# A change to a kernel

A Trainium2 kernel in raw Bass. Each change is traced through the code before it is run; then its result is given, and at the end why.

## The inputs

From the reference program:

~~~python
D_MODEL = 2048
BATCH = 1
SEQ = 256
DEPTH = 1
GRID_W = 64
CTX_LEN = 256
N_MIXERS = 3
N_MOD = 6
MLP_HIDDEN = 4 * D_MODEL
NORM_EPS = 1e-6
FNET_GROUPS = 8
FNET_GROUP_DIM = D_MODEL // FNET_GROUPS
HGRN_EXPAND = 128
HGRN_HEADS = D_MODEL // HGRN_EXPAND
HGRN_DK = HGRN_EXPAND
HGRN_DV = D_MODEL // HGRN_HEADS
HGRN_F = HGRN_HEADS * HGRN_DK
HGRN_CHUNK = 16
DIFF_HEAD_DIM = 128
DIFF_HEADS = D_MODEL // (2 * DIFF_HEAD_DIM)
DIFF_V_DIM = 2 * DIFF_HEAD_DIM
Q_BLOCK = 128
ROPE_BASE = 10000.0
F32 = jnp.float32
CHUNK = 64
HEAD_DIM = 128
N_HEADS_SB = 8
N_HEADS_FOX = 8
W_SB = N_HEADS_SB * HEAD_DIM
W_FOX = N_HEADS_FOX * HEAD_DIM
MIX_WIDTH = W_SB + W_FOX
IN_COLS = 3 * W_SB + 3 * W_FOX + N_HEADS_FOX
D_FF = 4 * D_MODEL
EPS = 1e-6
_drawn_inputs = setup_inputs
def setup_inputs(seed=0):
    out = dict(first_inputs(seed))
    for name, value in second_inputs(seed + 1).items():
        if name != "x":
            out[name + "_2"] = value
    return out
def setup_inputs(seed=0):
    import zlib
    import numpy as np
    out = dict(_drawn_inputs(seed))
    spreads = {}
    factors = {'b_mod': 3.573}
    for name, (base, spread) in spreads.items():
        noise = np.random.default_rng([zlib.crc32(name.encode()), seed]).standard_normal(out[name].shape)
        drawn = base * np.exp(spread * noise) if base else spread * noise
        out[name] = __import__('jax').numpy.asarray(drawn.astype(out[name].dtype))
    for name, factor in factors.items():
        out[name] = (out[name] * factor).astype(out[name].dtype)
    return out
~~~

## The kernel

This version passes the check below. Parts that the changes do not touch are left out, as marked.

~~~python
from collections import defaultdict
from contextlib import ExitStack, contextmanager
import numpy as np
import concourse.bass as bass
from concourse import mybir
P = 128
SEQ = 256
D = 2048
TT = SEQ // P
KT = D // P
CW = 512
NC = D // CW
HALVES = KT // 2
LEAD = 4
RAW = 4
QUARTERS = 4
HD = 128
HEADS = 8
GH = 4
GROUPS = 4
EPS = 1e-6
GROUP_DIM = 256
FG = D // GROUP_DIM
MASKED = -1e30
C_ID, C_GE, C_LE, C_ONE, C_SB, C_FOX = 0, 128, 256, 384, 512, 896
# ... lines 26 to 36 stand in the diff
SLOTS = {5: (("z", 0),), 7: (("z", 1), ("mid", 0)), 10: (("z", 2), ("mid", 1), ("out", 0)),
         13: (("z", 3), ("mid", 2), ("out", 1)), 15: (("mid", 3), ("out", 2)), 18: (("out", 3),),
         21: (("turn", 0),), 23: (("turn", 1),)}
# ... lines 40 to 45 left out
class Tally:
# ... lines 47 to 49 left out
    def at(self, name, d=0):
        v = self.c[name] + d
        per = self.per.get(name, 0)
# ... lines 53 to 58 stand in the diff
        return v if self.q is None or per == 0 else self.q * per + (v - self.start * per)
    @contextmanager
    def loop(self, eng, start, stop, **per):
        before = dict(self.c)
        with eng.Fori(start, stop) as q:
            self.q, self.start, self.per = q, start, per
            yield q
        self.q, self.start, self.per = None, 0, {}
        for name in set(self.c) | set(per):
            one = self.c[name] - before.get(name, 0)
            assert one == per.get(name, 0), (name, one)
            self.c[name] = before.get(name, 0) + one * (stop - start)
def in_column(g, r):
    kind, part = divmod(g, 2)
    return kind * 3 * HEADS * HD + r * HEADS * HD + part * CW
def program(nc, x, c_in, w_mod, b_mod, norm_g, w_mlp_in, w_mlp_out, fnet_w, g_attn, w_in, b_f,
# ... lines 75 to 81 left out
    with ctx:
        def sb(name, shape, dtype=f32):
            return ctx.enter_context(nc.sbuf_tensor(name, shape, dtype))
        def sem(name):
            return ctx.enter_context(nc.semaphore(name))
        raw = sb("raw", [P, RAW, 4 * CW])
# ... lines 88 to 95 left out
        scr = sb("scr", [P, 2 * D])
# ... lines 97 to 101 left out
        cols = sb("cols", [P, V_ALL])
        silu_t = sb("silu_t", [P, 2 * KT])
        silu_c = sb("silu_c", [P, KT])
        mcol = sb("mcol", [P, 4 * KT])
        scale1 = sb("scale1", [P, KT])
        scale2 = sb("scale2", [P, KT])
        shift1 = sb("shift1", [P, KT])
# ... lines 109 to 126 left out
        ps = ctx.enter_context(nc.psum_tensor("ps", [P, 8, CW], f32))
        def lin(n):
            return ps[:, 2 * (n % 2):2 * (n % 2) + 2, :]
        def side(b):
            return ps[:, 4 + b, :]
        ident = cst[:, C_ID:C_ID + P]
# ... lines 133 to 139 stand in the diff
                return grow[:, g * D // 2:(g + 1) * D // 2].rearrange("p (d n) -> p d n", d=2)
            return acc[:, :, (g - 2) * CW:(g - 1) * CW]
        gated_last = scr[:, 0:TT * CW].rearrange("p (t n) -> p t n", t=TT)
        relu = scr[:, 0:TT * CW].rearrange("p (t n) -> p t n", t=TT)
        hidden = scr[:, TT * CW:2 * TT * CW].rearrange("p (t n) -> p t n", t=TT)
        tables = extra[:, :].rearrange("p (t n) -> p t n", t=2)
# ... lines 146 to 150 left out
        heads = scr[:, TT * CW:2 * TT * CW].rearrange("p (t n) -> p t n", t=TT)
        normed = scr[:, 2 * TT * CW:3 * TT * CW].rearrange("p (t n) -> p t n", t=TT)
        sel = scr[0:HEADS, 3 * TT * CW:4 * TT * CW].rearrange("p (h n) -> p h n", h=HEADS)
        zs = extra[:, 0:768].rearrange("p (b n) -> p b n", b=2)
# ... lines 155 to 161 stand in the diff
        x_in, cst_in, dft_in, vec_in = sem("x_in"), sem("cst_in"), sem("dft_in"), sem("vec_in")
# ... lines 163 to 169 stand in the diff
        part_summed, part_read, part_cols = sem("part_summed"), sem("part_read"), sem("part_cols")
        squared = sem("squared")
        ms_ready, sd_ready, rstd_ready = sem("ms_ready"), sem("sd_ready"), sem("rstd_ready")
        yn_ready, rstd_q_ready = sem("yn_ready"), sem("rstd_q_ready")
        seq_done, seq_taken = sem("seq_done"), sem("seq_taken")
        scaled, dft_done = sem("scaled"), sem("dft_done")
        dft_high, dft_low = sem("dft_high"), sem("dft_low")
# ... lines 177 to 200 left out
        @block.sync
        def _(eng):
# ... lines 203 to 210 stand in the diff
                eng.dma_start(dst, src).then_inc(raw_loaded[slot], 16)
                t.add("raw")
# ... lines 213 to 239 stand in the diff
                    chunk(w1, j * 4 * P, q * D + step * CW)
                else:
# ... lines 242 to 247 stand in the diff
                        mlp_chunk(w_mlp_in, w_mlp_out, q, pos + 2)
# ... lines 249 to 255 stand in the diff
                for j in range(2):
                    if q < QUARTERS - 1:
                        chunk(w_mlp_in, j * 4 * P, (q + 1) * D)
# ... lines 259 to 276 left out
            for part in range(2):
                piece = slice(part * D // 2, (part + 1) * D // 2)
                for tt, ready in ((1, final_second), (0, final_first)):
                    eng.wait_ge(ready, part + 1)
                    eng.dma_start(outv[:, tt, piece], acc[:, tt, piece]).then_inc(out_done, 16)
            eng.wait_ge(out_done, 16 * 4)
        @block.gpsimd
# ... lines 284 to 293 stand in the diff
            eng.wait_ge(x_updated, TT * NC)
            eng.dma_start(grow[:, :], norm_g[3:4, :].broadcast_to([P, D])).then_inc(grow_in, 16)
# ... lines 296 to 303 left out
            eng.wait_ge(mod_read, 6)
# ... lines 305 to 307 left out
            eng.dma_start(grow[:, :], g_final.broadcast_to([P, D])).then_inc(grow_in, 16)
        @block.tensor
        def _(eng):
            t = Tally()
            def half(n, hh, high, low):
                slot = t.c["half"] % LEAD
                if t.c["half"] % 2 == 0:
                    t.add("chunk")
# ... lines 316 to 322 stand in the diff
                        wh = w_high[:, slot, kk * CW:(kk + 1) * CW]
                        wl = w_low[:, slot, kk * CW:(kk + 1) * CW]
                        ah = high[:, k, tt * P:(tt + 1) * P]
                        al = low[:, k, tt * P:(tt + 1) * P]
                        dst = lin(n)[:, tt, :]
                        eng.matmul(dst, ah, wh, start=(k == 0), stop=False)
                        eng.matmul(dst, ah, wl, start=False, stop=False)
# ... lines 330 to 352 stand in the diff
                for j in range(NC):
                    last = eng.matmul(side(j), ones, mod_acc(v)[:, j * CW:(j + 1) * CW], start=True, stop=True)
                last.then_inc(mod_read, 1)
                t.add("mod_cols")
# ... lines 357 to 360 left out
            def norm_turn(first, stop):
                for i in range(first, stop):
                    j, tt = divmod(i, TT)
                    t.add("norm")
                    eng.wait_ge(xn_ready, t.c["norm"])
                    turn(ps[:, TURN_BANKS[i], :], acc[:, tt, j * CW:(j + 1) * CW]).then_inc(n_posed, 1)
# ... lines 367 to 385 left out
            def mlp(start, stop, mods=(), mods_read=0):
# ... lines 387 to 394 left out
                with t.loop(eng, start, stop, half=64, chunk=32, raw=32 + len(mods), summed=NC, up=NC, t=2 * NC):
                    for c in range(NC):
                        if c < 2:
                            eng.wait_ge(summed, t.at("summed", c - 1))
                        else:
                            eng.wait_ge(up_taken, t.at("up", -1))
                        step(c, c, h_high, h_low, h_ready if c == 0 else lambda hh: None)
                        t.add("up")
                    for c in range(NC):
                        if c < 2:
                            eng.wait_ge(up_taken, t.at("up", c - 1))
                        else:
                            eng.wait_ge(summed, t.at("summed", -1))
                        def hidden_ready(hh):
                            if c == 0 and hh % 2 == 0:
                                eng.wait_ge(t_low, t.at("t", hh + 2 - 2 * NC) if hh < 6 else t.at("t", 0))
                        step(NC + c, c, u_high, u_low, hidden_ready)
                        t.add("summed")
            eng.wait_ge(vec_in, 16 * 8)
            eng.transpose(side(0)[:, 0:V_ALL], junk[0:V_ALL, 0:P], cst[0:V_ALL, C_ID:C_ID + V_ALL])\
               .then_inc(vec_turned, 1)
            eng.wait_ge(cst_in, 16)
            eng.wait_ge(yn_ready, TT)
            eng.wait_ge(dft_in, 16)
            def over_sequence(g):
                for d in range(2):
                    k = 2 * g + d
                    for tt in range(TT):
# ... lines 423 to 442 stand in the diff
                        eng.matmul(dst, tables[:, d, e * P:(e + 1) * P], seq_dft(g)[:, d, 0:SEQ],
                                   start=(d == 0), stop=False)
# ... lines 445 to 470 stand in the diff
                    eng.wait_ge(part_cols, i - 3)
# ... lines 472 to 479 stand in the diff
                for i in range(first, stop):
                    eng.wait_ge(x_updated, TT * NC + i + 1)
                    plain_turn(i, i + 1)
            turn_updated(0, 4)
            def forget_logits():
                eng.wait_ge(f_low, 1)
                for k in range(KT):
                    piece = slice(k * HEADS, (k + 1) * HEADS)
# ... lines 488 to 498 left out
            def forget_sums():
# ... lines 500 to 504 left out
                col = side(3)[:, SEQ:SEQ + 2 * HEADS]
# ... lines 506 to 508 left out
            def scores(g, i):
# ... lines 510 to 514 left out
                bank = side(1)
# ... lines 516 to 530 left out
            def middle(g, i):
# ... lines 532 to 535 left out
                bank = side(2)
# ... lines 537 to 630 left out
        def _(eng):
            t = Tally()
            def link(ins):
                ins.then_inc(act_link, 1)
                t.add("link")
                eng.wait_ge(act_link, t.at("link", 0))
# ... lines 637 to 665 left out
            def scale_turned(i, scale, shift):
# ... lines 667 to 671 left out
                for b in range(4):
# ... lines 673 to 677 left out
                    else:
                        last = eng.activation(dst, src, ACT.Identity, scale=scale[:, k:k + 1],
                                              bias=shift[:, k:k + 1])
# ... lines 681 to 723 left out
            eng.dma_start(extra[:, :].rearrange("p (t n) -> p t n", t=TT), dft.rearrange("(t p) n -> p t n", p=P))\
               .then_inc(dft_in, 16)
            eng.wait_ge(vec_ready, 1)
            eng.activation(silu_t[:, 0:KT], cols[:, V_C:V_C + KT], ACT.Exp, scale=-1.0).then_inc(silu_exp, 1)
# ... lines 728 to 733 left out
            for tt in range(TT):
                eng.activation(acc[:, tt, :], xs[:, tt, :], ACT.Copy, scale=rstd[:, tt:tt + 1])\
                   .then_inc(yn_ready, 1)
            for g in range(SEQ_AHEAD):
                eng.wait_ge(seq_done, g + 1 if g < SEQ_AHEAD - 1 else g + 2)
                for d in range(2):
# ... lines 740 to 747 stand in the diff
                for d in range(2):
                    k = 2 * g + d
# ... lines 750 to 773 stand in the diff
                if y < NC * HALVES - LEAD:
                    fnet_high()
                if y % HALVES == 7:
# ... lines 777 to 783 stand in the diff
            eng.wait_ge(mod_cols, 4)
            for i in range(TT * NC):
                if i % 2 == 0:
                    eng.wait_ge(part_cols, i // 2 + 1) if i < 6 else eng.wait_ge(mod_cols, 5)
# ... lines 788 to 798 left out
            def take_qkv(n):
# ... lines 800 to 802 left out
                if r < 2:
# ... lines 804 to 807 left out
                    dst, scale = stage, rstd_q if r == 0 else rstd
                else:
                    if g >= 2:
                        eng.wait_ge(o_ready, GH * (g - 1))
                    dst, scale = vv[:, g % 2, :, :], rstd
# ... lines 813 to 823 left out
            def score_logs(g, i):
# ... lines 825 to 832 left out
                else:
                    eng.wait_ge(mid_in, n + 1)
                    for tt, (a, b) in enumerate(((0, P), (P, 384))):
                        last = eng.activation(e[:, a:b], z[:, a:b], ACT.Exp,
                                              bias=negmax[:, tt * GH + i:tt * GH + i + 1],
# ... lines 838 to 905 left out
            for part in range(2):
                piece = acc[:, 0, part * D // 2:(part + 1) * D // 2]
                eng.activation(piece, piece, ACT.Copy, scale=rstd[:, 0:1]).then_inc(final_first, 1)
        @block.vector
        def _(eng):
            t = Tally()
            def link(ins):
                ins.then_inc(vec_link, 1)
                t.add("link")
                eng.wait_ge(vec_link, t.at("link", 0))
            def low_part():
                h = t.c["low"]
                slot = t.c["raw"] % RAW
                piece = slice((h % 2) * 2 * CW, (h % 2 + 1) * 2 * CW)
                eng.wait_ge(high_ready, t.at("low", 1))
                eng.tensor_tensor(w_low[:, h % LEAD, :], raw[:, slot, piece], w_high[:, h % LEAD, :].bitcast(f32),
                                  ALU.subtract).then_inc(raw_used if h % 2 else low_first, 1)
                t.add("low")
                if h % 2:
                    t.add("raw")
            def mod_tile(v, kk):
# ... lines 927 to 948 stand in the diff
                for j in range(NC):
                    piece = grow[:, j * CW:(j + 1) * CW]
                    ins = eng.tensor_tensor(piece, side(j), piece, ALU.mult)
                return ins
            def mean_square():
# ... lines 954 to 956 left out
                eng.tensor_scalar(ms[:, :], ms[:, :], 1.0 / D, EPS, ALU.mult, ALU.add).then_inc(ms_ready, 1)
            def invert():
                eng.wait_ge(sd_ready, t.c["root"])
                eng.reciprocal(rstd[:, :], sd[:, :]).then_inc(rstd_ready, 1)
                eng.wait_ge(rstd_ready, t.c["root"])
            def gate(c, dst=None):
                if dst is None:
                    eng.wait_ge(squared, t.c["squared"])
                else:
                    eng.wait_ge(summed, t.c["summed"])
                piece = acc[:, :, c * CW:(c + 1) * CW]
                row = grow[:, c * CW:(c + 1) * CW].unsqueeze(1).to_broadcast([P, TT, CW])
                eng.tensor_tensor(piece if dst is None else dst, piece, row, ALU.mult).then_inc(gated, 1)
                t.add("gated")
            def update(i, last=None):
                j, tt = divmod(i, TT)
                src = acc[:, tt, j * CW:(j + 1) * CW] if last is None or j < NC - 1 else last[:, tt, :]
                piece = xs[:, tt, j * CW:(j + 1) * CW]
                if i == 0:
                    eng.wait_ge(gated, t.c["gated"])
                eng.scalar_tensor_tensor(out=piece, in0=src, scalar=rstd[:, tt:tt + 1],
                                         in1=piece, op0=ALU.mult, op1=ALU.add).then_inc(x_updated, 1)
                t.add("squared")
                t.add("updated")
            def normalize(i):
                j, tt = divmod(i, TT)
                piece = slice(j * CW, (j + 1) * CW)
                if i == 0 and t.c["updated"]:
                    eng.wait_ge(x_updated, t.c["updated"])
                eng.tensor_scalar(acc[:, tt, piece], xs[:, tt, piece], rstd[:, tt:tt + 1], None, ALU.mult)\
                   .then_inc(xn_ready, 1)
            def split_h(i):
                j, tt = divmod(i, TT)
                t.add("norm")
                src = turned[:, i % 2, :].rearrange("p (b n) -> p b n", b=4)
                high = h_high[:, 4 * j:4 * j + 4, tt * P:(tt + 1) * P]
# ... lines 993 to 997 left out
            def add_step(target, n, c):
                eng.wait_ge(half_used, t.at("done", 0))
                piece = (acc if target is None else target)[:, :, c * CW:(c + 1) * CW]
                if target is None:
                    eng.tensor_copy(piece, lin(n)).then_inc(summed, 1)
                else:
                    eng.tensor_tensor(piece, lin(n), piece, ALU.add).then_inc(summed, 1)
                t.add("summed")
                t.add("squared", TT)
            def gain(c):
                eng.wait_ge(summed, t.at("summed", 0))
# ... lines 1009 to 1011 left out
            def mlp_body(target, q=0, mods=(), ahead=True, after=None, last=None):
                for y in range(64):
                    if y % HALVES == 7:
                        t.add("done", 8)
                        if y // HALVES >= NC:
                            add_step(target, y // HALVES, y // HALVES - NC)
                    if y == 63 and last is not None:
                        last()
# ... lines 1020 to 1026 stand in the diff
                        t.add("t")
                        eng.wait_ge(t_high, t.at("t", 0))
                        high = u_high[:, 4 * (c - 1):4 * c, tt * P:(tt + 1) * P]
                        eng.tensor_tensor(u_low[:, 4 * (c - 1):4 * c, tt * P:(tt + 1) * P],
                                          side(0).rearrange("p (b n) -> p b n", b=4), high.bitcast(f32),
                                          ALU.subtract).then_inc(t_low, 1)
                    if after is not None and hh == 1 and c > NC:
                        after(c - 1 - NC)
            eng.wait_ge(vec_turned, 1)
            eng.tensor_copy(cols[:, :], side(0)[:, 0:V_ALL]).then_inc(vec_ready, 1)
            eng.wait_ge(silu_exp, 1)
# ... lines 1038 to 1140 stand in the diff
                split_h(i)
                if i % 2:
                    low_part()
            eng.wait_ge(acc_init[5], 16)
            eng.wait_ge(acc_zero, 1)
# ... lines 1146 to 1152 stand in the diff
            mlp_body(acc, after=gate, last=lambda: gate(NC - 1, gated_last))
            mean_square()
            invert()
# ... lines 1156 to 1172 left out
            def forget_logit():
                eng.wait_ge(f_turned, 1)
                for tt in range(TT):
                    s = slice(tt * HEADS, (tt + 1) * HEADS)
                    last = eng.scalar_tensor_tensor(out=fl[:, s], in0=side(3)[:, s], scalar=rstd[:, tt:tt + 1],
# ... lines 1178 to 1187 left out
            def turned_qk(n, tt):
# ... lines 1189 to 1191 left out
                dst = (qT, kT)[r][:, g % 2, :, tt * P:(tt + 1) * P]
                eng.tensor_copy(dst, side(0).rearrange("p (h n) -> p h n", h=GH)).then_inc(a_turned, 1)
            def mask_scores(g, i):
# ... lines 1195 to 1204 left out
                for tt, (a, b) in enumerate(((0, P), (P, 384))):
                    last = eng.scalar_tensor_tensor(
# ... lines 1207 to 1334 left out
def kernel(x, c, ctx, c_ctx, w_mod, b_mod, norm_g, w_mlp_in, w_mlp_out, fnet_w_out, hgrn_w_in, hgrn_lb,
# ... lines 1336 to 1350 left out
    for name, a in given:
        arrays[f"in_{name}"] = a
        args.append(nc.dram_tensor(f"in_{name}", a.shape, mybir.dt.from_np(a.dtype), kind="ExternalInput").ap())
    args.append(nc.dram_tensor("out_x", (SEQ, D), mybir.dt.float32, kind="ExternalOutput").ap())
# ... lines 1355 to 1357 left out
~~~

## The check

Each version is built for the chip and then run in the instruction-level simulator with its race detector on. The run must end, and the outputs must be finite and agree with the reference within bounds. A version can fail by a data race, a semaphore race, a deadlock, NaN or inf, wrong values, a read of memory that it has not written, or a refusal by the build. The simulator fills memory that was never written with NaN and refuses most reads of bytes that still belong to an earlier tile.

## Change 1, to the kernel above

~~~diff
--- before.py
+++ after.py
@@ -26,11 +26,32 @@
 C_ALL = 1280
 V_C, V_G0, V_G2, V_GA, V_GM, V_GO = (KT * i for i in range(6))
 V_ALL = 6 * KT
-GATE_AHEAD = 15
-FNET_AFTER = range(2, 14)
 SEQ_AHEAD = 5
-GATE_ROWS = 10
-SHIFT_AT = GATE_AHEAD + len(FNET_AFTER) - KT
+GATE_ROWS = 9
+SC1, SH1, G1, SH2, SC2, G2, FNET = range(7)
+MOD_COLUMNS = (1, 0, 2, 3, 4, 5)
+EARLY_SHIFT = (1, 3, 6, 10, 14)
+BEHIND_CHUNK = (1, 1, 2, 1)
+FRONT = []
+for n in range(2 * KT):
+    early = sum(e < n for e in EARLY_SHIFT)
+    if n in EARLY_SHIFT:
+        FRONT.append((SH1, early))
+    elif n - early < KT:
+        FRONT.append((SC1, n - early))
+    else:
+        FRONT.append((SH1, n - KT))
+LATER = [(unit, kk) for unit in (G1, SH2, SC2) for kk in range(KT)]
+FRONT += [LATER.pop(0) for _ in range(2)]
+for ch in range(4 * NC):
+    FRONT.append((FNET, ch))
+    FRONT += [LATER.pop(0) for _ in range(BEHIND_CHUNK[ch % 4])]
+FRONT += LATER
+AT = {piece: n for n, piece in enumerate(FRONT)}
+ON_PE = sorted([AT[SH1, kk] for kk in range(len(EARLY_SHIFT))] + [AT[SH2, kk] for kk in (3, 5, 9, 12, 14)] +
+               [AT[SC2, kk] for kk in (0, 2, 4, 6, 8, 10, 12, 15)])
+SCALE_BANKS = (6, 7, 2, 3)
+SHIFT_BANK = 5
 MOD_AFTER = (2, 5, 8, 11, 14, 18, 22, 26)
 MOD_LOOPS = KT // len(MOD_AFTER)
 TURN_BANKS = (0, 1, 4, 5, 6, 7, 2, 3)
@@ -53,6 +74,9 @@
         return v if self.q is None or per == 0 else self.q * per + (v - self.start * per)
     def add(self, name, k=1):
         self.c[name] += k
+    def used(self, d=0):
+        n = self.c["raw"] + d
+        return self.at("raw", d - sum(p < n for p in ON_PE))
     def arrived(self):
         v = 16 * (self.c["raw"] // RAW + 1)
         per = 16 * (self.per.get("raw", 0) // RAW)
@@ -133,7 +157,7 @@
         ones = cst[:, C_ONE:C_ONE + P]
         h_high, h_low = h_both[:, :, 0, :], h_both[:, :, 1, :]
         def mod_acc(v):
-            return scr[:, 0:D] if v in (1, 3) else scr[:, D:2 * D]
+            return scr[:, 0:D] if v % 2 == 0 else scr[:, D:2 * D]
         def seq_dft(g):
             g %= SEQ_AHEAD
             if g < 2:
@@ -155,7 +179,7 @@
         ew = extra[:, 768:1536].rearrange("p (b n) -> p b n", b=2)
         negc = sb("negc", [HEADS, SEQ])
         raw_loaded = [sem(f"raw_loaded{i}") for i in range(RAW)]
-        raw_used = sem("raw_used")
+        raw_used, raw_used_pe = sem("raw_used"), sem("raw_used_pe")
         high_ready = sem("high_ready")
         low_first = sem("low_first")
         half_used = sem("half_used")
@@ -163,7 +187,8 @@
         grow_in, mask_in, sel_in = sem("grow_in"), sem("mask_in"), sem("sel_in")
         vec_turned, vec_ready = sem("vec_turned"), sem("vec_ready")
         act_link, vec_link, pool_link = sem("act_link"), sem("vec_link"), sem("pool_link")
-        silu_exp = sem("silu_exp")
+        silu_exp, silu_ready = sem("silu_exp"), sem("silu_ready")
+        shift_turned, shift_added = sem("shift_turned"), sem("shift_added")
         acc_init = [sem(f"acc_init{v}") for v in range(6)]
         mod_read = sem("mod_read")
         mod_cols = sem("mod_cols")
@@ -203,8 +228,11 @@
             t = Tally()
             def load(src, shape=None):
                 slot = t.c["raw"] % RAW
-                if t.c["raw"] >= RAW or t.q is not None:
-                    eng.wait_ge(raw_used, t.at("raw", 1 - RAW))
+                before = t.c["raw"] - RAW
+                if before in ON_PE:
+                    eng.wait_ge(raw_used_pe, ON_PE.index(before) + 1)
+                elif before >= 0 or t.q is not None:
+                    eng.wait_ge(raw_used, t.used(1 - RAW))
                 dst = raw[:, slot, :]
                 if shape is not None:
                     dst = dst.rearrange("p (k n) -> p k n", k=4)
@@ -213,27 +241,15 @@
             def chunk(w, row, col):
                 load(w[bass.ds(row, 4 * P), bass.ds(col, CW)].rearrange("(k p) n -> p k n", p=P), 4)
             def mod_tile(unit, kk):
-                load(w_mod[bass.ds(kk * P, P), unit * D:(unit + 1) * D])
-            for i in range(RAW):
-                if i == 2:
+                column = MOD_COLUMNS[unit] * D
+                load(w_mod[bass.ds(kk * P, P), column:column + D])
+            for n, (unit, k) in enumerate(FRONT):
+                if n == 2:
                     eng.wait_ge(vec_in, 16 * 8)
-                mod_tile(0, i)
-            for unit in range(2):
-                with t.loop(eng, 1 if unit == 0 else 0, KT // RAW, raw=RAW) as q:
-                    for i in range(RAW):
-                        mod_tile(unit, q * RAW + i)
-            for kk in range(GATE_AHEAD):
-                mod_tile(2, kk)
-            behind = [(2, kk) for kk in range(GATE_AHEAD, KT)] + [(3, kk) for kk in range(SHIFT_AT)]
-            for ch in range(4 * NC):
-                chunk(fnet_w, ch % 4 * 4 * P, ch // 4 * CW)
-                if ch in FNET_AFTER:
-                    mod_tile(*behind[ch - FNET_AFTER[0]])
-            for kk in range(SHIFT_AT, KT):
-                mod_tile(3, kk)
-            with t.loop(eng, 0, KT // RAW, raw=RAW) as q:
-                for i in range(RAW):
-                    mod_tile(4, q * RAW + i)
+                if unit == FNET:
+                    chunk(fnet_w, k % 4 * 4 * P, k // 4 * CW)
+                else:
+                    mod_tile(unit, k)
             def mlp_chunk(w1, w2, q, ch):
                 step, j = divmod(ch, 4)
                 if step < NC:
@@ -242,6 +258,7 @@
                     chunk(w2, q * D + j * 4 * P, (step - NC) * CW)
             chunk(w_mlp_in, 0, 0)
             chunk(w_mlp_in, 4 * P, 0)
+            eng.wait_ge(raw_used_pe, len(ON_PE))
             with t.loop(eng, 0, MOD_LOOPS, raw=32 + len(MOD_AFTER)) as q:
                 for pos in range(32):
                     if pos < 30:
@@ -249,7 +266,7 @@
                     else:
                         chunk(w_mlp_in, (pos - 30) * 4 * P, (q + 1) * D)
                     if pos in MOD_AFTER:
-                        mod_tile(5, q * len(MOD_AFTER) + MOD_AFTER.index(pos))
+                        mod_tile(G2, q * len(MOD_AFTER) + MOD_AFTER.index(pos))
             for q in range(MOD_LOOPS, QUARTERS):
                 for ch in range(2, 32):
                     mlp_chunk(w_mlp_in, w_mlp_out, q, ch)
@@ -284,10 +301,11 @@
         def _(eng):
             for v in range(6):
                 if v >= 2:
-                    eng.wait_ge(mod_read, v if v == 5 else v - 1)
+                    eng.wait_ge(mod_read, v - 1)
                 eng.memset(mod_acc(v), 0.0).then_inc(pool_link, 1)
                 eng.wait_ge(pool_link, v + 1)
-                eng.dma_start(mod_acc(v)[0:1, :], b_mod[0:1, v * D:(v + 1) * D]).then_inc(acc_init[v], 16)
+                eng.dma_start(mod_acc(v)[0:1, :], b_mod[0:1, MOD_COLUMNS[v] * D:(MOD_COLUMNS[v] + 1) * D])\
+                   .then_inc(acc_init[v], 16)
                 if v == 3:
                     eng.wait_ge(dft_done, FG)
                     eng.dma_start(grow[:, :], norm_g[1:2, :].broadcast_to([P, D])).then_inc(grow_in, 16)
@@ -316,7 +334,7 @@
                     eng.wait_ge(low_first, t.at("chunk", 0))
                 else:
                     t.add("raw")
-                    eng.wait_ge(raw_used, t.at("raw", 0))
+                    eng.wait_ge(raw_used, t.used())
                 for tt in range(TT):
                     for kk in range(2):
                         k = 2 * hh + kk
@@ -330,23 +348,49 @@
                         last = eng.matmul(dst, al, wh, start=False, stop=(k == KT - 1))
                 last.then_inc(half_used, 1)
                 t.add("half")
-            def sum_partitions_to_columns(v, place):
-                if place:
-                    eng.wait_ge(mod_cols, t.c["mod_cols"])
+            def last_read(unit, kk=KT - 1):
+                t.c["raw"] = AT[unit, kk] + 1
+                eng.wait_ge(raw_used, t.used())
+            def column_step(dst, weights, column, start, stop):
+                return eng.matmul(dst, weights, column, start=start, stop=stop, skip_group_check=True)
+            def mod_tile(unit, kk, bank):
+                n = AT[unit, kk]
+                eng.wait_ge(raw_loaded[n % RAW], 16 * (n // RAW + 1))
                 for j in range(KT):
-                    last = eng.matmul(ps[:, 3, place * KT + j:place * KT + j + 1],
-                                      mod_acc(v)[:, j * P:(j + 1) * P], ones[:, 0:1], start=True, stop=True)
+                    at = bank if unit != SC2 else SCALE_BANKS[j // 4]
+                    first = n == min(p for p in ON_PE if FRONT[p][0] == unit)
+                    last = column_step(ps[:, at, j:j + 1], raw[:, n % RAW, j * P:(j + 1) * P],
+                                       silu_c[:, kk:kk + 1], first and j % (4 if unit == SC2 else KT) == 0, False)
+                last.then_inc(raw_used_pe, 1)
+            def sum_partitions_to_columns(v, bank, started):
+                for j in range(KT):
+                    last = column_step(ps[:, bank, j:j + 1], mod_acc(v)[:, j * P:(j + 1) * P], ones[:, 0:1],
+                                       not started, True)
                 last.then_inc(mod_read, 1)
                 t.add("mod_cols")
+            def turn_shift():
+                eng.wait_ge(mod_cols, 2)
+                for e in range(2):
+                    dst = ps[:, 3, 2 * KT + e * FG:2 * KT + (e + 1) * FG]
+                    for d in range(2):
+                        last = eng.matmul(dst, tables[:, d, e * P:(e + 1) * P],
+                                          shift1[:, :].rearrange("p (g d) -> p d g", d=2)[:, d, :],
+                                          start=(d == 0), stop=(d == 1))
+                last.then_inc(shift_turned, 1)
             def sum_scale_2_by_quarters():
+                last_read(SC2, KT - 2)
+                n = AT[SC2, KT - 1]
+                eng.wait_ge(raw_loaded[n % RAW], 16 * (n // RAW + 1))
                 for part in range(4):
-                    if part < 3:
-                        eng.wait_ge(part_summed, part + 1)
-                    else:
-                        eng.wait_ge(raw_used, t.c["raw"])
-                    for j in range(4 * part, 4 * part + 4):
-                        last = eng.matmul(ps[:, TURN_BANKS[4 + part], j:j + 1],
-                                          mod_acc(4)[:, j * P:(j + 1) * P], ones[:, 0:1], start=True, stop=True)
+                    columns = range(4 * part, 4 * part + 4)
+                    for j in columns:
+                        last = column_step(ps[:, SCALE_BANKS[part], j:j + 1], raw[:, n % RAW, j * P:(j + 1) * P],
+                                           silu_c[:, KT - 1:KT], False, False)
+                    if part == 3:
+                        last.then_inc(raw_used_pe, 1)
+                    for j in columns:
+                        last = column_step(ps[:, SCALE_BANKS[part], j:j + 1], mod_acc(SC2)[:, j * P:(j + 1) * P],
+                                           ones[:, 0:1], False, True)
                     last.then_inc(part_read if part < 3 else mod_read, 1)
                 t.add("mod_cols")
             def sum_partitions_to_rows(v):
@@ -423,20 +467,29 @@
                         last = eng.matmul(side(2 * (g % 2) + d), acc[:, tt, k * P:(k + 1) * P],
                                           tables[:, tt, 0:2 * SEQ], start=(tt == 0), stop=(tt == 1))
                 last.then_inc(seq_done, 1)
+            eng.wait_ge(silu_ready, 1)
+            for kk in range(3):
+                mod_tile(SH1, kk, 1)
             for g in range(SEQ_AHEAD + 2):
+                if g == 0:
+                    eng.wait_ge(yn_ready, TT)
+                    eng.wait_ge(dft_in, 16)
                 if g >= 2:
                     eng.wait_ge(seq_taken, g - 1)
                 over_sequence(g)
-            for v in range(2):
-                t.add("raw", KT)
-                eng.wait_ge(raw_used, t.c["raw"])
-                sum_partitions_to_columns(v, v)
+                if g in (1, 4):
+                    mod_tile(SH1, 3 if g == 1 else 4, 1)
+            last_read(SC1)
+            sum_partitions_to_columns(SC1, 3, False)
             for g in range(FG):
                 eng.wait_ge(scaled, g + 1)
                 if g == FG - 3:
                     over_sequence(FG - 1)
                 if g >= 2:
                     eng.wait_ge(dft_low, g - 1)
+                if g == FG - 1:
+                    last_read(SH1)
+                    sum_partitions_to_columns(SH1, 1, True)
                 for e in range(2):
                     dst = lin(g)[:, 0, e * SEQ:(e + 1) * SEQ]
                     for d in range(2):
@@ -445,26 +498,39 @@
                         last = eng.matmul(dst, tables[:, d, 2 * SEQ + e * P:2 * SEQ + (e + 1) * P],
                                           seq_dft(g)[:, d, SEQ:2 * SEQ], start=False, stop=(d == 1))
                 last.then_inc(dft_done, 1)
+            turn_shift()
             eng.wait_ge(dft_low, FG)
-            t.add("raw", GATE_AHEAD)
+            eng.wait_ge(shift_added, 1)
             for c in range(NC):
                 if c >= 2:
                     eng.wait_ge(summed, c - 1)
                 for hh in range(HALVES):
+                    ch = 4 * c + hh // 2
+                    if hh % 2 == 0:
+                        t.c["raw"] = AT[FNET, ch]
                     half(c, hh, h_high, h_low)
-                    ch = 4 * c + hh // 2
-                    if hh % 2 and ch in FNET_AFTER:
-                        t.add("raw")
                     if hh % 2 and ch == GATE_ROWS:
-                        sum_partitions_to_rows(2)
+                        last_read(G1)
+                        sum_partitions_to_rows(G1)
+                    if hh % 2 and ch in (12, 13):
+                        if ch == 12:
+                            eng.wait_ge(mod_cols, 3)
+                        mod_tile(SH2, 3 if ch == 12 else 5, SHIFT_BANK)
                 t.add("summed")
-            t.add("raw", KT - SHIFT_AT)
-            eng.wait_ge(raw_used, t.c["raw"])
+            for kk in (9, 12, 14):
+                mod_tile(SH2, kk, SHIFT_BANK)
             eng.wait_ge(summed, NC)
-            sum_partitions_to_columns(3, 2)
-            norm_turn(0, 4)
+            mod_tile(SC2, 0, None)
+            last_read(SH2)
+            sum_partitions_to_columns(SH2, SHIFT_BANK, True)
+            for kk in (2, 4, 6):
+                mod_tile(SC2, kk, None)
+            norm_turn(0, 3)
+            mod_tile(SC2, 8, None)
             eng.wait_ge(mod_cols, 4)
-            t.add("raw", KT)
+            norm_turn(3, 4)
+            for kk in (10, 12):
+                mod_tile(SC2, kk, None)
             sum_scale_2_by_quarters()
             for i in range(4, 8):
                 if i < 7:
@@ -472,8 +538,9 @@
                 else:
                     eng.wait_ge(mod_cols, 5)
                 norm_turn(i, i + 1)
+            t.c["raw"] = len(FRONT)
             mlp(0, MOD_LOOPS, MOD_AFTER)
-            sum_partitions_to_rows(5)
+            sum_partitions_to_rows(G2)
             mlp(MOD_LOOPS, QUARTERS, mods_read=6)
             t.add("stage", TT * NC)
             def turn_updated(first, stop):
@@ -740,8 +807,8 @@
                     last = eng.activation(seq_dft(g)[:, d, :], side(2 * (g % 2) + d), ACT.Copy)
                 last.then_inc(seq_taken, 1)
             eng.wait_ge(seq_taken, SEQ_AHEAD)
-            eng.wait_ge(mod_cols, 2)
-            def scale_and_shift(g):
+            eng.wait_ge(mod_cols, 1)
+            def scale_groups(g):
                 if g >= SEQ_AHEAD:
                     eng.wait_ge(seq_done, g + 1)
                     eng.wait_ge(dft_done, g - SEQ_AHEAD + 1)
@@ -750,24 +817,18 @@
                     dst = seq_dft(g)[:, d, :]
                     ins = eng.activation(dst, dst if g < SEQ_AHEAD else side(2 * (g % 2) + d), ACT.Copy,
                                          scale=scale1[:, k:k + 1])
-                link(ins)
-                for d in range(2):
-                    k = 2 * g + d
-                    at0 = seq_dft(g)[:, d, 0:1]
-                    last = eng.activation(at0, at0, ACT.Identity, bias=shift1[:, k:k + 1])
-                last.then_inc(scaled, 1)
-            scale_and_shift(0)
+                ins.then_inc(scaled, 1)
+            scale_groups(0)
             for g in range(FG):
                 if g + 1 < FG:
-                    scale_and_shift(g + 1)
+                    scale_groups(g + 1)
                 eng.wait_ge(dft_done, g + 1)
                 eng.activation(h_high[:, 2 * g:2 * g + 2, :],
                                lin(g)[:, 0, :].rearrange("p (e s) -> p e s", e=2), ACT.Copy).then_inc(dft_high, 1)
-            t.add("raw", 2 * KT + GATE_AHEAD)
             def fnet_high():
+                if t.c["high"] % 2 == 0:
+                    t.c["raw"] = AT[FNET, t.c["high"] // 2]
                 high_part()
-                if t.c["high"] % 2 == 0 and t.c["high"] // 2 - 1 in FNET_AFTER:
-                    t.add("raw")
             for _ in range(LEAD):
                 fnet_high()
             for y in range(NC * HALVES):
@@ -777,7 +838,7 @@
                     t.add("done", 8)
                     t.add("summed")
                     step_squares(acc, y // HALVES, t.c["summed"])
-            t.add("raw", KT - SHIFT_AT + KT)
+            t.c["raw"] = len(FRONT)
             root()
             residual_squares()
             root()
@@ -927,22 +988,32 @@
                 slot = t.c["raw"] % RAW
                 eng.wait_ge(raw_loaded[slot], t.arrived())
                 if t.c["raw"]:
-                    eng.wait_ge(raw_used, t.at("raw", 0))
+                    eng.wait_ge(raw_used, t.used())
                 eng.scalar_tensor_tensor(out=mod_acc(v), in0=raw[:, slot, :], scalar=silu_c[:, bass.ds(kk, 1)],
                                          in1=mod_acc(v), op0=ALU.mult, op1=ALU.add).then_inc(raw_used, 1)
                 t.add("raw")
-            def mod_columns(v, place):
+            def mod_columns(v, bank):
                 eng.wait_ge(mod_read, v + 1)
-                col = mcol[:, place * KT:(place + 1) * KT]
-                src = ps[:, 3, place * KT:(place + 1) * KT]
-                if place == 0:
-                    link(eng.tensor_copy(col, src))
-                    eng.tensor_scalar(shift1[:, :], col, float(SEQ), None, ALU.mult).then_inc(mod_cols, 1)
-                elif place == 2:
-                    eng.tensor_copy(col, src).then_inc(mod_cols, 1)
-                else:
+                src = ps[:, bank, 0:KT]
+                if v == SC1:
                     eng.scalar_tensor_tensor(out=scale1[:, :], in0=src, scalar=1.0, in1=cols[:, V_G0:V_G0 + KT],
                                              op0=ALU.add, op1=ALU.mult).then_inc(mod_cols, 1)
+                elif v == SH1:
+                    eng.tensor_scalar(shift1[:, :], src, float(SEQ), None, ALU.mult).then_inc(mod_cols, 1)
+                else:
+                    eng.tensor_copy(mcol[:, 2 * KT:3 * KT], src).then_inc(mod_cols, 1)
+            def add_shift():
+                col0, sum0 = mcol[:, 0:KT], mcol[:, KT:2 * KT]
+                added = ps[:, 3, 2 * KT:2 * KT + 2 * FG].rearrange("p (e g) -> p g e", e=2)
+                eng.wait_ge(dft_high, FG)
+                eng.wait_ge(dft_low, FG)
+                link(eng.tensor_tensor(col0, h_high[:, :, 0].bitcast(f32), h_low[:, :, 0].bitcast(f32), ALU.add))
+                eng.wait_ge(shift_turned, 1)
+                link(eng.tensor_tensor(sum0.rearrange("p (g e) -> p g e", e=2), added,
+                                       col0.rearrange("p (g e) -> p g e", e=2), ALU.add))
+                link(eng.tensor_copy(h_high[:, :, 0], sum0))
+                eng.tensor_tensor(h_low[:, :, 0], sum0, h_high[:, :, 0].bitcast(f32), ALU.subtract)\
+                   .then_inc(shift_added, 1)
             def mod_rows(v, loads):
                 eng.wait_ge(mod_read, v + 1)
                 eng.wait_ge(grow_in, 16 * loads)
@@ -1020,7 +1091,7 @@
                     if y < 60 or ahead:
                         low_part()
                         if t.c["low"] % 2 == 0 and (y // 2) in mods:
-                            mod_tile(5, q * len(mods) + mods.index(y // 2))
+                            mod_tile(G2, q * len(mods) + mods.index(y // 2))
                     c, hh = divmod(y, HALVES)
                     if 1 <= c <= NC and hh in (1, 3):
                         tt = hh // 2
@@ -1038,103 +1109,85 @@
             eng.wait_ge(vec_ready, 1)
             link(eng.tensor_scalar(silu_t[:, KT:2 * KT], silu_t[:, 0:KT], 1.0, None, ALU.add))
             link(eng.reciprocal(silu_t[:, 0:KT], silu_t[:, KT:2 * KT]))
-            link(eng.tensor_tensor(silu_c[:, :], silu_t[:, 0:KT], cols[:, V_C:V_C + KT], ALU.mult))
-            eng.wait_ge(acc_init[0], 16)
-            for i in range(2 * RAW):
-                mod_tile(0, i)
-                if i == 2 * RAW - 2:
+            eng.tensor_tensor(silu_c[:, :], silu_t[:, 0:KT], cols[:, V_C:V_C + KT], ALU.mult).then_inc(silu_ready, 1)
+            eng.wait_ge(silu_ready, 1)
+            def front_tile(n):
+                unit, kk = FRONT[n]
+                if n in ON_PE:
+                    return
+                if all(p in ON_PE for p in range(n) if FRONT[p][0] == unit):
+                    eng.wait_ge(acc_init[unit], 16)
+                t.c["raw"] = n
+                mod_tile(unit, kk)
+            for n in range(AT[FNET, 0]):
+                front_tile(n)
+                if n == 4:
                     t.add("squared", TT * NC)
                     mean_square()
-            invert()
-            with t.loop(eng, 2, KT // RAW, raw=RAW) as q:
-                for i in range(RAW):
-                    mod_tile(0, q * RAW + i)
-            eng.wait_ge(acc_init[1], 16)
-            for i in range(2 * RAW):
-                mod_tile(1, i)
-                if i == 2 * RAW - 1:
-                    mod_columns(0, 0)
-            with t.loop(eng, 2, KT // RAW, raw=RAW) as q:
-                for i in range(RAW):
-                    mod_tile(1, q * RAW + i)
-            eng.wait_ge(acc_init[2], 16)
-            for i in range(GATE_AHEAD):
-                mod_tile(2, i)
-                if i == 2:
-                    mod_columns(1, 1)
-                g = i - (GATE_AHEAD - FG)
-                if g >= 0:
+                elif n == 5:
+                    invert()
+                elif n == AT[SC1, KT - 1] + 1:
+                    mod_columns(SC1, 3)
+                g = n - (AT[FNET, 0] - FG - 1)
+                if 0 <= g < FG:
                     eng.wait_ge(dft_high, g + 1)
                     eng.tensor_tensor(h_low[:, 2 * g:2 * g + 2, :],
                                       lin(g)[:, 0, :].rearrange("p (e s) -> p e s", e=2),
                                       h_high[:, 2 * g:2 * g + 2, :].bitcast(f32), ALU.subtract).then_inc(dft_low, 1)
-            behind = [(2, kk) for kk in range(GATE_AHEAD, KT)] + [(3, kk) for kk in range(KT)]
-            def next_tile():
-                v, kk = behind.pop(0)
-                if kk == 0:
-                    eng.wait_ge(acc_init[v], 16)
-                if (v, kk) == (4, KT - 1):
-                    last_scale_tile()
-                else:
-                    mod_tile(v, kk)
-            for y in range(-LEAD, NC * HALVES):
-                if y < NC * HALVES - LEAD:
-                    low_part()
-                    ch = t.c["low"] // 2 - 1
-                    if t.c["low"] % 2 == 0 and ch in FNET_AFTER:
-                        next_tile()
-                elif y < NC * HALVES - 1:
-                    next_tile()
-                if y < 0:
-                    continue
-                c, hh = divmod(y, HALVES)
-                if hh == 7:
+                if n == AT[SH1, KT - 1] + 1:
+                    mod_columns(SH1, 1)
+            add_shift()
+            def mod_behind(ch):
+                for n in range(AT[FNET, ch] + 1, AT[FNET, ch + 1] if ch < 4 * NC - 1 else AT[SH2, 6]):
+                    front_tile(n)
+            for ch in range(4 * NC):
+                t.c["raw"] = AT[FNET, ch]
+                low_part()
+                low_part()
+                if ch == GATE_ROWS + 4:
+                    gate(1)
+                if ch >= 5 and ch % 4 == 1:
                     t.add("done", 8)
-                    add_step(None, c, c)
-                if y == 2 * GATE_ROWS + 3:
-                    mod_rows(2, 1).then_inc(mod_cols, 1)
+                    add_step(None, ch // 4 - 1, ch // 4 - 1)
+                if ch == GATE_ROWS + 3:
+                    mod_rows(G1, 1).then_inc(mod_cols, 1)
                     eng.wait_ge(mod_cols, 3)
-                elif y == 2 * GATE_ROWS + 5:
                     gate(0)
-                elif y == 2 * GATE_ROWS + 7:
-                    gate(1)
-            def last_scale_tile():
-                slot = t.c["raw"] % RAW
-                eng.wait_ge(raw_loaded[slot], t.arrived())
-                eng.wait_ge(raw_used, t.c["raw"])
-                for part in range(4):
-                    piece = slice(part * CW, (part + 1) * CW)
-                    sums = mod_acc(4)[:, piece]
-                    eng.scalar_tensor_tensor(out=sums, in0=raw[:, slot, piece], scalar=silu_c[:, KT - 1:KT],
-                                             in1=sums, op0=ALU.mult, op1=ALU.add)\
-                       .then_inc(part_summed if part < 3 else raw_used, 1)
-                t.add("raw")
-            behind += [(4, kk) for kk in range(KT)]
-            left = len(behind)
-            for i in range(left):
-                next_tile()
-                if i == 0:
+                mod_behind(ch)
+            for n in range(AT[SH2, 6], len(FRONT)):
+                front_tile(n)
+                behind = n - AT[SH2, 6]
+                if behind == 1:
                     gate(NC - 2)
-                elif i == 1:
+                elif behind == 4:
+                    t.add("done", 8)
+                    add_step(None, NC - 1, NC - 1)
+                elif behind == 5:
                     gate(NC - 1)
                     mean_square()
-                elif i == 2:
+                elif behind == 7:
                     invert()
-                elif 3 <= i < 11:
-                    update(i - 3)
-                elif i == 12:
+                    for i in range(2):
+                        update(i)
+                elif behind == 9:
+                    for i in range(2, 5):
+                        update(i)
+                elif behind == 11:
+                    for i in range(5, 8):
+                        update(i)
+                elif behind == 13:
                     mean_square()
-                elif i == 13:
-                    invert()
-                if 13 <= i < 17:
-                    for piece in range(TT):
-                        normalize(TT * (i - 13) + piece)
-                if i == left - KT + 1:
-                    mod_columns(3, 2)
+                    mod_columns(SH2, SHIFT_BANK)
+                elif behind in (15, 17):
+                    if behind == 15:
+                        invert()
+                    for i in range(4 * (behind // 17), 4 * (behind // 17) + 4):
+                        normalize(i)
+            t.c["raw"] = len(FRONT)
             for part in range(4):
                 piece = slice(part * KT // 4, (part + 1) * KT // 4)
                 eng.wait_ge(part_read, part + 1) if part < 3 else eng.wait_ge(mod_read, 5)
-                eng.scalar_tensor_tensor(out=scale2[:, piece], in0=ps[:, TURN_BANKS[4 + part], piece], scalar=1.0,
+                eng.scalar_tensor_tensor(out=scale2[:, piece], in0=ps[:, SCALE_BANKS[part], piece], scalar=1.0,
                                          in1=cols[:, V_G2:V_G2 + KT][:, piece], op0=ALU.add, op1=ALU.mult)\
                    .then_inc(part_cols if part < 3 else mod_cols, 1)
             for i in range(TT * NC):
@@ -1146,7 +1199,7 @@
             with t.loop(eng, 0, MOD_LOOPS, low=64, raw=32 + len(MOD_AFTER), t=2 * NC, done=64, squared=TT * NC,
                         summed=NC) as q:
                 mlp_body(acc, q, MOD_AFTER)
-            mod_rows(5, 2).then_inc(mod_cols, 1)
+            mod_rows(G2, 2).then_inc(mod_cols, 1)
             for q in range(MOD_LOOPS, QUARTERS - 1):
                 mlp_body(acc)
             eng.wait_ge(mod_cols, 6)
~~~

### Trace

1. Hunks in order.
 - Constants: a schedule `FRONT` of 96 tiles, a set `ON_PE`, `SCALE_BANKS` 6, 7, 2, 3, `SHIFT_BANK` 5, `GATE_ROWS` 9.
 - `Tally.used`: raw count less the tiles read on TensorE.
 - `mod_acc`: even units take the first half of `scr`, odd units the second.
 - Semaphores `raw_used_pe`, `silu_ready`, `shift_turned`, `shift_added`.
 - Sync: loads walk `FRONT`. A slot last used by an `ON_PE` tile waits on `raw_used_pe`. One extra wait stands before the loop.
 - Gpsimd: `mod_read` waits v - 1, and `b_mod` columns permuted.
 - Tensor: `mod_tile` accumulates into banks 1, 5 and the scale banks. `turn_shift` writes bank 3. Waits sit inside the `g == 0` trip.
 - Scalar: the shift is no longer added and `scaled` follows the scale. `t.c["raw"]` is set directly.
 - Vector: `silu_ready`, `front_tile`, `add_shift` on `h_high`/`h_low` column 0, and a new order of gates, updates and normalizes.

2. `FRONT` by hand. Tiles 0 to 6 are SC1 0, SH1 0, SC1 1, SH1 1, SC1 2, SC1 3, SH1 2. SC1 ends at 20, and SH1 5 to 15 are 21 to 31. G1 0 and 1 are 32 and 33. FNET chunks sit at 34, 36, 38, 41, 43, 45, 47, 50, 52, 54, 56, 59, 61, 63, 65, 68. SH2 6 is 70, SC2 0 is 80 and SC2 15 is 95. `ON_PE` is 1, 3, 6, 10, 14, 66, 69, 73, 76, 78, 80, 82, 84, 86, 88, 90, 92, 95: 18 tiles. The length 96 equals the old 5*16+16, so slots and `arrived` keep their phase.

3. Does the sync loop miss a slot wait? In the loop, pos 1 has raw 99 and before = 95, which is in `ON_PE`. It emits `raw_used_pe >= 18` for both trips, so in q = 1 nothing in that load itself waits for tile 135. The preceding load (raw 98) waits for 98 - 3 - 17 = 78, which at q = 1 is 118. With all 18 TensorE tiles excluded, 118 uses mean tiles 0 to 135 are done. The same queue passes that wait first, so the slot is free. The suspicion closes.

4. First trips of the vector queue. `for n in range(AT[FNET, 0]): front_tile(n)`, with `if n == 4: ... mean_square()` and `elif n == 5: invert()`. Both follow the tile of that n.
 - n = 0: tile 0 in slot 0, no slot wait; `raw_used` becomes 1.
 - n = 1: skipped, in `ON_PE`.
 - n = 2: tile 2, `raw_used` 2.
 - n = 3: skipped.
 - n = 4: load 4 has before = 0, waits `used(-3)` = 1, and is met. `raw_used` 3, then `mean_square()`.
 - n = 5: (SC1, 3), not in `ON_PE`. `mod_tile` waits `raw_loaded[1]` for 16*(5//4+1) = 32, that is, load 5.

5. What lets load 5 go? Sync: `before = 5 - 4 = 1`, `if before in ON_PE: eng.wait_ge(raw_used_pe, ON_PE.index(before) + 1)`, so `raw_used_pe >= 1`. The only increments are in tensor's `mod_tile` and, far later, `sum_scale_2_by_quarters`. The first is `mod_tile(SH1, 0, 1)`, behind `eng.wait_ge(silu_ready, 1)`.

6. What precedes that on the tensor queue? The diff adds inside the loop `if g == 0: eng.wait_ge(yn_ready, TT)` and `eng.wait_ge(dft_in, 16)`. The kernel already has, straight after the `vec_turned` transpose, `eng.wait_ge(cst_in, 16)`, `eng.wait_ge(yn_ready, TT)`, `eng.wait_ge(dft_in, 16)`, and only then `def over_sequence`. Is that earlier pair removed? The hunk that touches this region starts at old line 423, inside the body of `over_sequence`. The hunk before it starts at old 330 with offset +18 and adds 26 net lines, giving +44, which is exactly 467 - 423. No hunk covers the older waits, so they stay. The tensor queue therefore stops at `yn_ready >= 2` before it reads tile 1.

7. What makes `yn_ready` 2? Scalar: `eng.activation(acc[:, tt, :], xs[:, tt, :], ACT.Copy, scale=rstd[:, tt:tt + 1]).then_inc(yn_ready, 1)`. `rstd` is written by the vector `invert()`: `eng.reciprocal(rstd[:, :], sd[:, :]).then_inc(rstd_ready, 1)`. The scalar wait on `rstd_ready` lies in lines left out. A passing earlier version needs such an ordering before that read. The first `invert()` now stands after `front_tile(5)`.

8. The cycle: vector waits in `front_tile(5)` for load 5; sync waits for `raw_used_pe >= 1`; tensor waits for `yn_ready >= 2`; scalar waits for the first `invert()`, which stands behind vector's wait. Could load 5 slip past? Sync is one program-ordered queue and its wait precedes the DMA. Could another tile satisfy `raw_loaded[1] >= 32`? Slot 1 holds tiles 1, 5, 9, and only load 1 has added 16. Before the change, every raw tile ahead of `invert()` was consumed by vector itself, so the old wait did no harm. The cycle has no exit.

9. Remaining places, briefly.
 - `last_read(G1)` after chunk 9 needs tile 58, behind chunk 10. Vector needs high halves 20 and 21, which reuse the slots of halves 16 and 17, already used. No cycle.
 - Bank 5 is written after `mod_cols >= 3`, once `mod_rows(G1, 1)` has read banks 4 to 7.
 - Banks 2 and 3 for SC2 follow `wait_ge(summed, NC)`.
 - Accumulation: bank 1 has one `start` at j = 0 of the first tile, and each scale bank has one at j % 4 == 0. As the Trainium skill's PSUM page states, the start clears the bits of the whole bank, and later columns overwrite and then add. The final sum uses start False. Correct.
 - `add_shift` adds tables' product with SEQ*shift to column 0, equal by linearity to the removed bias, and tensor waits for `shift_added`.

10. Weighing: the bank reuse, slot counts and shift algebra close. One fault is certain on every schedule and is met within the first six tiles: the retained `yn_ready` wait stands ahead of the first TensorE tile reads. A stale `rstd` read by scalar would need a missing wait, which the earlier passing version argues against. The forecast is a deadlock among sync, tensor, scalar and vector.

Verdict before the run: it deadlocks (chance of passing: 4 in 100).

### Result

The version deadlocked.

~~~text
DeadlockException: Deadlock detected!
simulate(): machine quiescent with 18 timeline(s) still parked — deadlock:
  core 0 I-10122: parked on SemWait { wait: SyncWait { sync_type: semaphore, id: 101, ant_name: Some("raw_loaded1"), wait_mode: sem_ge_imm, wait_value: Some(32), wait_reg: None }, receive_overhead_ns: 11 }
  core 0 I-1228: parked on SemWait { wait: SyncWait { sync_type: semaphore, id: 131, ant_name: Some("mod_read"), wait_mode: sem_ge_imm, wait_value: Some(1), wait_reg: None }, receive_overhead_ns: 35 }
  core 0 I-1265: parked on SemWait { wait: SyncWait { sync_type: semaphore, id: 140, ant_name: Some("yn_ready"), wait_mode: sem_ge_imm, wait_value: Some(2), wait_reg: None }, receive_overhead_ns: 12 }
  core 0 I-60: parked on SemWait { wait: SyncWait { sync_type: semaphore, id: 105, ant_name: Some("raw_used_pe"), wait_mode: sem_ge_imm, wait_value: Some(1), wait_reg: None }, receive_overhead_ns: 0 }
  core 0 I-7653: parked on SemWait { wait: SyncWait { sync_type: semaphore, id: 139, ant_name: Some("rstd_ready"), wait_mode: sem_ge_imm, wait_value: Some(1), wait_reg: None }, receive_overhead_ns: 8 }
[cut]
~~~

## Trying a fix

Step 8 of the trace holds: in the cut message, raw_loaded1 at 32 is vector's wait, raw_used_pe at 1 sync's, yn_ready at 2 tensor's and rstd_ready at 1 scalar's. The older yn_ready and dft_in waits must go; their copies under g == 0 still guard over_sequence.

~~~diff
--- before.py
+++ after.py
@@ -459,6 +459,4 @@
                .then_inc(vec_turned, 1)
             eng.wait_ge(cst_in, 16)
-            eng.wait_ge(yn_ready, TT)
-            eng.wait_ge(dft_in, 16)
             def over_sequence(g):
                 for d in range(2):
~~~

TensorE can now read tiles 1, 3 and 6 after silu_ready, which frees load 5 and lets vector reach its first invert(). Those reads need only raw, silu_c and bank 1, and the first DFT product keeps both waits. The message cannot show later faults of the new schedule, such as a bank conflict or wrong sums. The slot and count order recounts cleanly, so passing is likelier than not. Chance of passing: 80 in 100.

The patched version passed the check.

The run confirms that the cycle is gone and that no later fault shows in the simulator; the patched version was not run on a chip. The patch cures the fault by deleting only the older pair of waits. It gives up no part of the change. The copies under `if g == 0` keep the order before `over_sequence(0)`.

## Why change 1 failed

The rule comes from the code: before it frees a ring slot, a consumer must not wait on work that stands behind the load that reuses that slot. Before the change vector alone freed the raw slots ahead of `invert()`, so an early tensor wait blocked no load.

The waits are real semaphore waits, and the Trainium skill on debugging hangs lists unsatisfiable waits as a cause of hangs, so a chip would hang too (not run).

The trace in hindsight. The forecast was right, and by the real cause. Steps 5 to 8 decided it: `before` = 1, the wait on `raw_used_pe`, and the retained `yn_ready` wait. Step 6's offset check recounts: 18 + 26 = 44 = 467 - 423. The patched version deletes exactly the pair that step found.

The 18 entries of `ON_PE`, the 96 tiles and the value 78, or 118 in the second trip, recount.

Step 7 inferred a wait on `rstd_ready` in left-out lines, and the message bears it out. Step 9's closings on banks, starts and shift algebra stand in the patched version too, so its pass supports them in the simulator and leaves the chip open. No second fault showed.

To carry over. When a change hands some tiles of a shared load ring to another engine, walk that engine's queue from its first instruction to each slot release. Check that no wait on the way, including an older one that the diff does not show, depends on work that stands behind a load which needs that release.
